# FFN gate/up projections reworked to keep activations stationary and stream weights, with token-major results transposed back and the down projection interleaved

A Trainium2 kernel in Tile, reviewed for correctness before it was run.

## The reference

~~~python
import math
import jax, jax.numpy as jnp
from jax import lax
import numpy as np
D_MODEL = 2048
BATCH = 1
SEQ = 256
DEPTH = 1
MIX_DIM = D_MODEL
RWKV_HEAD = 64
RWKV_DIM = MIX_DIM // 2
RWKV_HEADS = RWKV_DIM // RWKV_HEAD
RWKV_DECAY_LORA = max(32, int(round(1.8 * RWKV_DIM ** 0.5 / 32)) * 32)
RWKV_AAA_LORA = max(32, int(round(1.8 * RWKV_DIM ** 0.5 / 32)) * 32)
RWKV_MV_LORA = max(32, int(round(0.6 * RWKV_DIM ** 0.5 / 32)) * 32)
RWKV_GATE_LORA = max(32, int(round(0.6 * RWKV_DIM ** 0.8 / 32)) * 32)
RWKV_GN_EPS = RWKV_HEAD * 1e-5
RWKV_L2_EPS = 1e-12
GDN_HEAD = 128
GDN_V_DIM = MIX_DIM - RWKV_DIM
GDN_V_HEADS = GDN_V_DIM // GDN_HEAD
GDN_QK_HEADS = GDN_V_HEADS // 2
GDN_QK_DIM = GDN_QK_HEADS * GDN_HEAD
GDN_CONV = 4
GDN_CHUNK = 64
GDN_L2_EPS = 1e-6
GDN_NORM_EPS = 1e-6
D_FF = -(-8 * D_MODEL // (3 * 256)) * 256
NORM_EPS = 1e-5
N_RWKV_IN = 3 * RWKV_DIM + RWKV_DECAY_LORA + RWKV_AAA_LORA + RWKV_GATE_LORA
N_GDN_IN = 2 * GDN_QK_DIM + 2 * GDN_V_DIM + 2 * GDN_V_HEADS
N_IN = N_RWKV_IN + N_GDN_IN
kernel_name = 'hybrid_rwkv7_gdn_trunk'
def split_cols(p, sizes):
    offsets = np.cumsum(np.array(sizes))[:-1].tolist()
    return jnp.split(p, offsets, axis=-1)
def rms_norm(x, w, eps=NORM_EPS):
    x32 = x.astype(jnp.float32)
    y = x32 * lax.rsqrt(jnp.mean(x32 * x32, axis=-1, keepdims=True) + eps)
    return (y * w.astype(jnp.float32)).astype(x.dtype)
def l2_normalize(x, eps):
    x32 = x.astype(jnp.float32)
    return x32 * lax.rsqrt(jnp.sum(x32 * x32, axis=-1, keepdims=True) + eps)
def token_shift_lerp(p, mu):
    prev = jnp.pad(p, ((0, 0), (1, 0), (0, 0)))[:, :-1]
    return p + (prev - p) * mu
def causal_depthwise_conv(x, w):
    K, C = w.shape
    return lax.conv_general_dilated(
        x, w[:, None, :].astype(x.dtype), window_strides=(1,), padding=((K - 1, 0),),
        dimension_numbers=('NWC', 'WIO', 'NWC'), feature_group_count=C)
def rwkv7_recurrence(r, w, k, v, a, b):
    B, T, H, N = r.shape
    def step(S, inp):
        r_t, w_t, k_t, v_t, a_t, b_t = inp
        Sa = jnp.einsum('bhvk,bhk->bhv', S, a_t)
        S = S * w_t[:, :, None, :] + Sa[..., None] * b_t[:, :, None, :] + v_t[..., None] * k_t[:, :, None, :]
        return S, jnp.einsum('bhvk,bhk->bhv', S, r_t)
    xs = tuple(jnp.moveaxis(t, 1, 0) for t in (r, w, k, v, a, b))
    S0 = jnp.zeros((B, H, N, N), jnp.float32)
    _, y = lax.scan(step, S0, xs)
    return jnp.moveaxis(y, 0, 1)
def rwkv7_mixer(p, vres, v_first, mu, w0, w_up, a0, a_up, g_up, k_k, k_a, r_k, ln_w, ln_b):
    B, T, _ = p.shape
    H, N = RWKV_HEADS, RWKV_HEAD
    p = token_shift_lerp(p.astype(jnp.float32), mu)
    r, k, v, wd, ad, gd = split_cols(
        p, (RWKV_DIM, RWKV_DIM, RWKV_DIM, RWKV_DECAY_LORA, RWKV_AAA_LORA, RWKV_GATE_LORA))
    w = -jax.nn.softplus(-(w0 + jnp.tanh(wd) @ w_up)) - 0.5
    decay = jnp.exp(-jnp.exp(w))
    if vres is None:
        v_first = v
    else:
        vd, v_up, v0 = vres
        v = v + (v_first - v) * jax.nn.sigmoid(v0 + vd @ v_up)
    a = jax.nn.sigmoid(a0 + ad @ a_up)
    g = jax.nn.sigmoid(gd) @ g_up
    heads = lambda t: t.reshape(B, T, H, N)
    kk = l2_normalize(heads(k * k_k), RWKV_L2_EPS)
    k = k * (1.0 + (a - 1.0) * k_a)
    r, k, v, a, decay = map(heads, (r, k, v, a, decay))
    y = rwkv7_recurrence(r, decay, k, v, -kk, kk * a)
    mean = jnp.mean(y, axis=-1, keepdims=True)
    var = jnp.mean(jnp.square(y - mean), axis=-1, keepdims=True)
    y = ((y - mean) * lax.rsqrt(var + RWKV_GN_EPS)).reshape(B, T, RWKV_DIM) * ln_w + ln_b
    bonus = (jnp.sum(r * k * r_k, axis=-1, keepdims=True) * v).reshape(B, T, RWKV_DIM)
    return (y + bonus) * g, v_first
def gated_delta_rule_chunked(q, k, v, g, beta):
    B, T, H, dk = q.shape
    dv = v.shape[-1]
    C = GDN_CHUNK
    NC = T // C
    q = l2_normalize(q, GDN_L2_EPS) * (dk ** -0.5)
    k = l2_normalize(k, GDN_L2_EPS)
    def to_chunks(t):
        t = t.reshape((B, NC, C, H) + t.shape[3:])
        return jnp.moveaxis(t, 3, 1)
    q, k, v, g, beta = map(to_chunks, (q, k, v, g, beta))
    g = jnp.cumsum(g, axis=-1)
    idx = jnp.arange(C)
    causal = idx[:, None] >= idx[None, :]
    strict = idx[:, None] > idx[None, :]
    gamma = jnp.exp(jnp.where(causal, g[..., :, None] - g[..., None, :], -jnp.inf))
    k_beta = k * beta[..., None]
    v_beta = v * beta[..., None]
    L = jnp.where(strict, jnp.einsum('bhnid,bhnjd->bhnij', k_beta, k) * gamma, 0.0)
    eye = jnp.eye(C, dtype=L.dtype)
    rhs = jnp.concatenate([v_beta, k_beta * jnp.exp(g)[..., None]], axis=-1)
    sol = lax.linalg.triangular_solve(L + eye, rhs, left_side=True, lower=True, unit_diagonal=True)
    u, w = sol[..., :dv], sol[..., dv:]
    A_qk = jnp.einsum('bhnid,bhnjd->bhnij', q, k) * gamma
    q_g = q * jnp.exp(g)[..., None]
    g_last = g[..., -1]
    k_g = k * jnp.exp(g_last[..., None] - g)[..., None]
    def step(S, inp):
        u_i, w_i, qg_i, kg_i, A_i, gl_i = inp
        v_new = u_i - jnp.einsum('bhck,bhkv->bhcv', w_i, S)
        o = jnp.einsum('bhck,bhkv->bhcv', qg_i, S) + jnp.einsum('bhij,bhjv->bhiv', A_i, v_new)
        S = S * jnp.exp(gl_i)[..., None, None] + jnp.einsum('bhck,bhcv->bhkv', kg_i, v_new)
        return S, o
    xs = tuple(jnp.moveaxis(t, 2, 0) for t in (u, w, q_g, k_g, A_qk, g_last))
    S0 = jnp.zeros((B, H, dk, dv), jnp.float32)
    _, o = lax.scan(step, S0, xs)
    return o.transpose(1, 0, 3, 2, 4).reshape(B, T, H, dv)
def gdn_mixer(p, conv_w, A_log, dt_bias, norm_w):
    B, T, _ = p.shape
    p = p.astype(jnp.float32)
    qkv, z, a, b = split_cols(p, (2 * GDN_QK_DIM + GDN_V_DIM, GDN_V_DIM, GDN_V_HEADS, GDN_V_HEADS))
    qkv = jax.nn.silu(causal_depthwise_conv(qkv, conv_w.astype(jnp.float32)))
    q, k, v = split_cols(qkv, (GDN_QK_DIM, GDN_QK_DIM, GDN_V_DIM))
    rep = GDN_V_HEADS // GDN_QK_HEADS
    q = jnp.repeat(q.reshape(B, T, GDN_QK_HEADS, GDN_HEAD), rep, axis=2)
    k = jnp.repeat(k.reshape(B, T, GDN_QK_HEADS, GDN_HEAD), rep, axis=2)
    v = v.reshape(B, T, GDN_V_HEADS, GDN_HEAD)
    g = -jnp.exp(A_log) * jax.nn.softplus(a + dt_bias)
    beta = jax.nn.sigmoid(b)
    o = gated_delta_rule_chunked(q, k, v, g, beta)
    o = o * lax.rsqrt(jnp.mean(o * o, axis=-1, keepdims=True) + GDN_NORM_EPS) * norm_w
    o = o * jax.nn.silu(z.reshape(B, T, GDN_V_HEADS, GDN_HEAD))
    return o.reshape(B, T, GDN_V_DIM)
def setup_inputs(seed: int = 0) -> dict:
    key = jax.random.key(seed)
    ks = iter(jax.random.split(key, 40))
    L, D, Lv = DEPTH, D_MODEL, DEPTH - 1
    def nrm(shape, scale):
        return jax.random.normal(next(ks), shape, jnp.float32) * scale
    def unif(shape, lo, hi):
        return jax.random.uniform(next(ks), shape, jnp.float32, lo, hi)
    dt = jnp.exp(unif((L, GDN_V_HEADS), math.log(1e-3), math.log(1e-1)))
    return {
        'x': nrm((BATCH, SEQ, D), 1.0),
        'attn_norm_w': 1.0 + nrm((L, D), 0.05),
        'w_in': nrm((L, D, N_IN), D ** -0.5),
        'rwkv_mu': unif((L, N_RWKV_IN), 0.0, 1.0),
        'rwkv_w0': unif((L, RWKV_DIM), -6.0, -0.5),
        'rwkv_w_up': nrm((L, RWKV_DECAY_LORA, RWKV_DIM), 0.1 * RWKV_DECAY_LORA ** -0.5),
        'rwkv_a0': nrm((L, RWKV_DIM), 0.1),
        'rwkv_a_up': nrm((L, RWKV_AAA_LORA, RWKV_DIM), 0.5 * RWKV_AAA_LORA ** -0.5),
        'rwkv_g_up': nrm((L, RWKV_GATE_LORA, RWKV_DIM), RWKV_GATE_LORA ** -0.5),
        'rwkv_k_k': 0.85 + nrm((L, RWKV_DIM), 0.05),
        'rwkv_k_a': 1.0 + nrm((L, RWKV_DIM), 0.05),
        'rwkv_r_k': -0.04 + nrm((L, RWKV_HEADS, RWKV_HEAD), 0.02),
        'rwkv_ln_w': 1.0 + nrm((L, RWKV_DIM), 0.05),
        'rwkv_ln_b': nrm((L, RWKV_DIM), 0.02),
        'vres_down': nrm((Lv, D, RWKV_MV_LORA), D ** -0.5),
        'vres_mu': unif((Lv, RWKV_MV_LORA), 0.0, 1.0),
        'vres_up': nrm((Lv, RWKV_MV_LORA, RWKV_DIM), 0.5 * RWKV_MV_LORA ** -0.5),
        'vres_v0': 1.0 + nrm((Lv, RWKV_DIM), 0.1),
        'gdn_conv_w': nrm((L, GDN_CONV, 2 * GDN_QK_DIM + GDN_V_DIM), 0.5),
        'gdn_A_log': jnp.log(unif((L, GDN_V_HEADS), 1.0, 16.0)),
        'gdn_dt_bias': jnp.log(jnp.expm1(dt)),
        'gdn_norm_w': 1.0 + nrm((L, GDN_HEAD), 0.05),
        'w_out': nrm((L, MIX_DIM, D), MIX_DIM ** -0.5),
        'ffn_norm_w': 1.0 + nrm((L, D), 0.05),
        'ffn_w_gate': nrm((L, D, D_FF), D ** -0.5),
        'ffn_w_up': nrm((L, D, D_FF), D ** -0.5),
        'ffn_w_down': nrm((L, D_FF, D), D_FF ** -0.5),
        'final_norm_w': 1.0 + nrm((D,), 0.05),
    }
def reference(x, attn_norm_w, w_in, rwkv_mu, rwkv_w0, rwkv_w_up, rwkv_a0, rwkv_a_up, rwkv_g_up,
              rwkv_k_k, rwkv_k_a, rwkv_r_k, rwkv_ln_w, rwkv_ln_b, vres_down, vres_mu, vres_up, vres_v0,
              gdn_conv_w, gdn_A_log, gdn_dt_bias, gdn_norm_w, w_out, ffn_norm_w, ffn_w_gate, ffn_w_up,
              ffn_w_down, final_norm_w):
    v_first = None
    for l in range(DEPTH):
        h = rms_norm(x, attn_norm_w[l])
        if l == 0:
            w_cat = w_in[0]
        else:
            w_cat = jnp.concatenate([w_in[l], vres_down[l - 1]], axis=1)
        proj = h @ w_cat
        p_rwkv = proj[..., :N_RWKV_IN]
        p_gdn = proj[..., N_RWKV_IN:N_IN]
        if l == 0:
            vres = None
        else:
            vd = token_shift_lerp(proj[..., N_IN:].astype(jnp.float32), vres_mu[l - 1])
            vres = (vd, vres_up[l - 1], vres_v0[l - 1])
        y_a, v_first = rwkv7_mixer(p_rwkv, vres, v_first, rwkv_mu[l], rwkv_w0[l], rwkv_w_up[l],
                                   rwkv_a0[l], rwkv_a_up[l], rwkv_g_up[l], rwkv_k_k[l], rwkv_k_a[l],
                                   rwkv_r_k[l], rwkv_ln_w[l], rwkv_ln_b[l])
        y_b = gdn_mixer(p_gdn, gdn_conv_w[l], gdn_A_log[l], gdn_dt_bias[l], gdn_norm_w[l])
        y = jnp.concatenate([y_a, y_b], axis=-1).astype(x.dtype)
        x = x + y @ w_out[l]
        h = rms_norm(x, ffn_norm_w[l])
        x = x + (jax.nn.silu(h @ ffn_w_gate[l]) * (h @ ffn_w_up[l])) @ ffn_w_down[l]
    return rms_norm(x, final_norm_w)
_drawn_inputs = setup_inputs
def setup_inputs(seed=0):
    import zlib
    import numpy as np
    out = dict(_drawn_inputs(seed))
    spreads = {}
    factors = {'rwkv_w_up': 8.0,
     'rwkv_a0': 3.628,
     'rwkv_k_k': 4.233,
     'rwkv_k_a': 2.788,
     'rwkv_r_k': 3.46,
     'rwkv_ln_w': 2.842,
     'rwkv_ln_b': 7.611,
     'gdn_norm_w': 2.836}
    for name, (base, spread) in spreads.items():
        noise = np.random.default_rng([zlib.crc32(name.encode()), seed]).standard_normal(out[name].shape)
        drawn = base * np.exp(spread * noise) if base else spread * noise
        out[name] = __import__('jax').numpy.asarray(drawn.astype(out[name].dtype))
    for name, factor in factors.items():
        out[name] = (out[name] * factor).astype(out[name].dtype)
    return out
~~~

## The kernel before

This version passed the check below.

Parts that the change does not touch are left out, as marked.

~~~python
import math
from contextlib import ExitStack
import concourse.bass as bass
import concourse.tile as tile
from concourse import mybir
from concourse.masks import make_identity
from concourse._compat import with_exitstack
F32 = mybir.dt.float32
BF16 = mybir.dt.bfloat16
I32 = mybir.dt.int32
F32R = mybir.dt.float32r
AF = mybir.ActivationFunctionType
ALU = mybir.AluOpType
AX = mybir.AxisListType
P = 128
T = 256
D = 2048
KB = D // P
DFF = 5632
NFB = DFF // P
C = 64
NCH = T // C
DECAY = math.exp(-0.5)
NORM_EPS = 1e-5
GN_EPS = 64 * 1e-5
RL2_EPS = 1e-12
GL2_EPS = 1e-6
GNORM_EPS = 1e-6
VEC = {}
_n = 0
for _name, _w in (("mu_k", 8), ("mu_r", 8), ("mu_v", 8), ("mu_l", 3), ("om", 27), ("w0", 8), ("a0", 8), ("k_k", 8),
                  ("k_a", 8), ("r_k", 8), ("ln_w", 8), ("ln_b", 8), ("conv", 64), ("gnw", 1),
                  ("attn_w", 16), ("ffn_w", 16), ("alog", 1), ("dtb", 1), ("eps", 5), ("half", 1), ("ka2", 8), ("kb2", 8)):
    VEC[_name] = _n
    _n += _w
NVEC = _n
OMU = VEC["om"] - VEC["mu_k"]
HI = 1000000
FIRST = "xwxxxwxxwxx"
RAW, WH, WL = 3, 4, 4
@with_exitstack
def trunk_kernel(ctx, tc, xT, vecs, fnw, w_up, a_up, g_up, w_in, w_ab, w_out, w_gu, w_dn, out):
    nc = tc.nc
    V, S, G, PE, SY = nc.vector, nc.scalar, nc.gpsimd, nc.tensor, nc.sync
    cp_ = ctx.enter_context(tc.tile_pool(name="consts", bufs=1))
    wp = ctx.enter_context(tc.tile_pool(name="weights", bufs=1))
    act = ctx.enter_context(tc.tile_pool(name="act", bufs=4))
    pm = ctx.enter_context(tc.tile_pool(name="pm", bufs=2, space=bass.MemoryType.PSUM))
    dr = ctx.enter_context(tc.tile_pool(name="dr", bufs=1, space=bass.MemoryType.DRAM))
    def hi():
        return tc.high_priority(offset=HI)
    def together(ms, after=(), sync=True):
        kind = mybir.DependencyClass
        for a in after:
            tc.add_manual_dep(ms[0].ins, a.ins.name, mybir.DependencyInfo(kind.Sync, mybir.DependencyReason.DATA),
                              reason="together")
        for a, b in zip(ms, ms[1:]):
            tc.add_manual_dep(b.ins, a.ins.name, mybir.DependencyInfo(kind.NoSync, mybir.DependencyReason.DATA),
                              reason="together")
    def mps(name, tag="mr"):
        return pm.tile([P, 512], F32, tag=tag, name=name)
    vec = cp_.tile([P, NVEC], F32, name="vec")
    with hi():
        SY.dma_start(out=vec, in_=vecs)
    def vc(name, i=0, rows=slice(0, P)):
        c = VEC[name] + i
        return vec[rows, c:c + 1]
    ident = cp_.tile([P, P], F32, name="ident")
    make_identity(nc, ident)
    bones = cp_.tile([P, P], F32, name="bones")
    G.memset(bones, 0.0)
    G.memset(bones[0:64, 0:64], 1.0)
    G.memset(bones[64:128, 64:128], 1.0)
    cmat = cp_.tile([P, P], F32, name="cmat")
    V.scalar_tensor_tensor(cmat, bones, -1.0 / 64, ident, ALU.mult, ALU.add)
    tmask = cp_.tile([P, P], F32, name="tmask")
    G.memset(tmask, 1.0)
# ... lines 78 to 82 left out
    smask = cp_.tile([P, T], BF16, name="smask")
# ... lines 84 to 87 left out
    for i, val in enumerate((NORM_EPS, GN_EPS, RL2_EPS, GL2_EPS, 128 * GL2_EPS)):
        G.memset(eps[:, i:i + 1], val)
    e_norm, e_gn, e_r, e_g, e_q = [eps[:, i:i + 1] for i in range(5)]
    half = vc("half")
    G.memset(half, 0.5)
    cols = lambda n, w=8: vec[:, VEC[n]:VEC[n] + w]
    for n in ("w0", "a0"):
        V.tensor_scalar(cols(n), cols(n), 0.5, None, ALU.mult)
# ... lines 96 to 98 left out
    rstd = cp_.tile([P, T], F32, name="rstd")
    twa = cp_.tile([P, T], F32, name="twa")
    sgd1 = cp_.tile([P, T], F32, name="sgd1")
    sgd2 = cp_.tile([P, T], F32, name="sgd2")
    G.memset(sgd2, 0.0)
    WC = [cp_.tile([P, NCH, 4], F32, name=f"WC{i}") for i in range(2)]
    GS = cp_.tile([P, T], F32, name="GS")
    GT = cp_.tile([P, 2, 104], F32, name="GT")
    egc = cp_.tile([P, 8, NCH], F32, name="egc")
    prs = [cp_.tile([P, 260], F32, name=f"pr{i}") for i in range(2)]
    for pr in prs:
        G.memset(pr[:, 0:4], 0.0)
    def rsqrt(y, xh, tag):
        a = cp_.tile([P, 16], F32, tag=f"rsqrt_{tag}", name="rsqrt", bufs=1)[:, 0:y.shape[1]]
        V.tensor_scalar(y.bitcast(I32), xh.bitcast(I32), -0.5, 1593268703.0, ALU.mult, ALU.add)
        for _ in range(3):
            V.scalar_tensor_tensor(a, y, -1.0, y, ALU.mult, ALU.mult)
            V.tensor_tensor(a, a, xh, ALU.mult)
            V.scalar_tensor_tensor(y, a, 1.5, y, ALU.add, ALU.mult)
    side = []
    class Side:
        def __init__(self, gen):
            self.gen, self.cond, self.done = gen, None, False
            side.append(self)
        def step(self):
            if self.cond is not None:
                if not self.cond():
                    return False
                self.cond = None
            try:
                self.cond = next(self.gen)
            except StopIteration:
                self.done = True
                side.remove(self)
            return True
    def tick():
        for g in list(side):
            while not g.done and g.step():
                pass
    def drain():
        while side:
            assert any([g.step() for g in list(side)])
    first = []
    def load_split(src):
        with hi():
            if first:
                raw = first.pop(0)
            else:
                raw = wp.tile([P, 1024], F32, tag="raw", name="raw", bufs=RAW)
                SY.dma_start(out=raw, in_=src)
            return halves_of(raw, lambda: (wp.tile([P, 512], F32R, tag="wh", name="wh", bufs=WH),
                                           wp.tile([P, 512], F32R, tag="wl", name="wl", bufs=WL)))
    def halves_of(raw, places):
        parts = []
        for h in range(2):
            hs = slice(h * 512, h * 512 + 512)
            wh, wl = places()
            S.activation(wh, raw[:, hs], AF.Copy)
            V.tensor_tensor(wl, raw[:, hs], wh, ALU.subtract)
            parts.append((wh, wl))
        return parts
    def proj(parts, wide=False, tag="pb"):
        ps = pm.tile([P, 512], F32, tag=tag, name="psb")
        for j, (src, rhs) in enumerate(parts):
            products(ps, load_split(src), rhs, j == 0, j == len(parts) - 1, wide)
        return ps
    def products(ps, parts, rhs, first, last, wide=False):
        for k in range(8):
            wh, wl = parts[k // 4]
            ks = slice(k % 4 * P, k % 4 * P + P)
            rt, ri = rhs[k]
            st, sp = first and k == 0, last and k == 7
            if wide:
                PE.matmul(ps, wh[:, ks], rt[:, ri, :], start=st, stop=False)
                PE.matmul(ps[:, T:], wl[:, ks], rt[:, ri, 0:T], start=False, stop=sp)
            else:
                PE.matmul(ps[:, 0:T], wh[:, ks], rt[:, ri, 0:T], start=st, stop=False)
                PE.matmul(ps[:, 0:T], wh[:, ks], rt[:, ri, T:], start=False, stop=False)
                PE.matmul(ps[:, 0:T], wl[:, ks], rt[:, ri, 0:T], start=False, stop=sp)
            tick()
    prn = [0]
    def evac_norm(ps):
        prn[0] += 1
        pr = prs[prn[0] % 2]
        V.tensor_tensor(pr[:, 4:260], ps[:, 0:T], rstd, ALU.mult)
        return pr
    def evac_shift(ps, mu, out):
        with hi():
            pr = evac_norm(ps)
            S.activation(out, pr[:, 4:260], AF.Copy, scale=vec[:, mu + OMU:mu + OMU + 1])
            V.scalar_tensor_tensor(out, pr[:, 3:259], vec[:, mu:mu + 1], out, ALU.mult, ALU.add)
        return pr
    def split(hi_ap, lo_ap, src, scale=None):
        if scale is None:
            S.activation(hi_ap, src, AF.Copy)
            V.tensor_tensor(lo_ap, src, hi_ap, ALU.subtract)
        else:
            S.activation(hi_ap, src, AF.Copy, scale=scale)
            V.scalar_tensor_tensor(lo_ap, src, scale, hi_ap, ALU.mult, ALU.subtract)
    xT4 = xT.rearrange("p (k t) -> p k t", k=KB)
    rp = tc.alloc_tile_pool(name="rp", bufs=1)
    gp = tc.alloc_tile_pool(name="gp", bufs=1, side="right")
    xs = []
    xraw = rp.tile([P, KB, T], F32, tag="AT1", name="xraw")
    ssb = rp.tile([P, 4, 2, T], F32, tag="bkn1", name="ssb")
    w_first = [w_in[0], w_in[1], w_ab]
    with hi():
        nx = 0
        for c in FIRST:
            if c == "x":
                SY.dma_start(out=xraw[:, nx:nx + 2, :], in_=xT4[:, nx:nx + 2, :])
                nx += 2
            else:
                raw = wp.tile([P, 1024], F32, tag="raw", name="raw", bufs=RAW)
                for cs in (slice(0, 512), slice(512, 1024)) if not first else (slice(0, 1024),):
                    SY.dma_start(out=raw[:, cs], in_=w_first[len(first)][0][:, cs])
                first.append(raw)
    def split_x(q):
        with hi():
            t = act.tile([P, 4, 2 * T], F32R, tag="act", name=f"xs{q}")
            for k in range(4):
                split(t[:, k, 0:T], t[:, k, T:], xraw[:, 4 * q + k, :], vc("attn_w", 4 * q + k))
            xs.append(t)
    ps_first = [mps("psb", tg) for tg in ("mc", "mg", "mc")]
    for q in range(2):
        for i in range(3):
            if not xs:
                split_x(0)
            parts = load_split(w_first[i][q])
            if len(xs) < 4:
                split_x(len(xs))
            products(ps_first[i], parts, [(xs[2 * q + k // 4], k % 4) for k in range(8)], q == 0, q == 1)
    late = cp_.tile([P, 1], F32, name="late")
    V.tensor_scalar(late, xs[3][:, 3, 511:512], 0.0, 0.0, ALU.min, ALU.max)
    ps = mps("ps_ss")
    for q in range(4):
        qs = slice(4 * q, 4 * q + 4)
        sqx = rp.tile([P, 4, T], F32, tag=("ar1", "UV1")[q % 2], name=f"sqx{q}")
        S.activation(sqx, xraw[:, qs, :], AF.Square, bias=late)
        V.tensor_tensor(ssb[:, q], sqx[:, 0:2, :], sqx[:, 2:4, :], ALU.add)
        if q:
            G.tensor_tensor(ssb[:, 0], ssb[:, 0], ssb[:, q], ALU.add)
    together([PE.matmul(ps[:, 0:T], half.to_broadcast([P, P]), ssb[:, 0, m, :], start=(m == 0), stop=(m == 1))
              for m in range(2)])
    S.activation(rstd, ps[:, 0:T], AF.Sqrt, bias=e_norm, scale=2.0 / D)
    V.reciprocal(rstd, rstd)
    xk = [(xs[k // 4], k % 4) for k in range(KB)]
    def proj_in(cb):
        return proj([(w_in[cb, q], xk[8 * q:8 * q + 8]) for q in range(2)])
    def sigmoid(o, x):
        S.activation(o, x, AF.Tanh, scale=0.5)
        V.tensor_scalar(o, o, 0.5, 0.5, ALU.mult, ALU.add)
    pl = rp.tile([P, 2, T], F32, tag="kt", name="pl", bufs=2)
# ... lines 252 to 256 left out
    pl2 = rp.tile([P, T], F32, tag="al1", name="pl2")
# ... lines 258 to 262 left out
    gu = rp.tile([P, T], F32, tag="i4", name="gu")
    V.tensor_scalar(gu[ra, :], pr[ra, 4:260], vc("dtb", 0, ra), None, ALU.add)
    inv_busy = [False]
    def tri_inverse(ip, load_blocks, load_bd, store, dst, nm, psk, sign=1):
        yield lambda: not inv_busy[0]
        inv_busy[0] = True
        A = ip.tile([P, 32, 32], F32, tag="i1", name=f"A_{nm}")
        load_blocks(A)
        Bd = ip.tile([P, 8, 32], F32, tag="i5", name=f"Bd_{nm}")
        load_bd(Bd)
        X = ip.tile([P, 16, 32], F32, tag="i2", name=f"X_{nm}")
# ... lines 274 to 277 left out
        tmp = ip.tile([P, 16, 32], F32, tag="i3", name=f"tmp_{nm}")
        yield None
        for j in range(31):
            n, m = 31 - j, j // 2 + 1
            V.tensor_tensor(tmp[:, 0:m, 0:n], X[:, 0:m, j:j + 1].to_broadcast([P, m, n]),
                             A[:, j:j + 1, j + 1:32].to_broadcast([P, m, n]), ALU.mult)
            V.tensor_tensor(X[:, 0:m, j + 1:32], X[:, 0:m, j + 1:32], tmp[:, 0:m, 0:n],
                            ALU.add if sign > 0 else ALU.subtract)
            if j % 4 == 3:
                yield None
        sX = dr.tile([2, 32, 32, 32], F32, name=f"sX_{nm}")
        for h in range(2):
            SY.dma_start(out=sX.rearrange("b u (c h) i -> h (b u) c i", h=2)[h], in_=X[h * 64:h * 64 + 64])
        st = ip.tile([P, 2, 8, 32], F32, tag="i3", name=f"st_{nm}")
        for b in range(2):
            SY.dma_start(out=st[:, b], in_=sX[b].rearrange("(g q) m j -> (q m) g j", q=4))
        for x in range(2):
            for b in range(2):
                store(x, b, sX[b, x * 16:x * 16 + 16].rearrange("u c i -> c u i"))
        Fd = ip.tile([P, 8, 32], F32, tag="i6", name=f"Fd_{nm}")
        tn = ip.tile([P, 8, 32], F32, tag="i4", name=f"tn_{nm}")
# ... lines 299 to 320 left out
    def prep(hf):
        pool = (gp, rp)[hf]
        lw = rp.tile([P, 512], F32, tag="lw", name=f"lw{hf}")
# ... lines 324 to 326 left out
        ar = pool.tile([P, 4, NCH, 2, C], F32, tag=f"ar{hf}", name=f"ar{hf}")
        AT = pool.tile([P, 2, 4, NCH, P], F32, tag=f"AT{hf}", name=f"AT{hf}")
        bkn = pool.tile([P, 4, NCH, P], F32, tag=f"bkn{hf}", name=f"bkn{hf}")
        UV = pool.tile([P, NCH, 4, P], F32, tag=f"UV{hf}", name=f"UV{hf}")
        G.memset(UV[0:64, 0], 0.0)
        sA = dr.tile([64, 2, 16, 64], F32, name=f"sA{hf}")
        def c4(ap):
            return ap.rearrange("p (c t) -> p c t", c=NCH)
        for gr in range(2):
# ... lines 336 to 340 left out
            sq = rp.tile([P, 2, T], F32, tag="sq2", name=f"sq{hf}{gr}")
# ... lines 342 to 349 left out
            for pi in range(2):
                f = hf * 4 + gr * 2 + pi
                ts = slice(pi * T, pi * T + T)
                cum = rp.tile([P, T], F32, tag=f"cum{pi}", name=f"cum{hf}{gr}{pi}")
                a = rp.tile([P, T], F32, tag=f"al{pi}", name=f"al{hf}{gr}{pi}")
# ... lines 355 to 366 left out
            rs = rp.tile([P, 16], F32, tag="rs", name=f"rs{hf}{gr}")
            Es = []
            for pi in range(2):
                E = rp.tile([P, NCH, C + 1], F32, tag=f"E{pi}", name=f"E{hf}{gr}{pi}")
# ... lines 371 to 377 left out
            rb_ = rp.tile([P, 8, C], F32, tag="bk", name=f"rb{hf}{gr}")
# ... lines 379 to 386 left out
            for pi in range(2):
# ... lines 388 to 392 left out
                bk = rp.tile([P, NCH, 2, C], F32, tag="bk", name=f"bk{hf}{p}")
# ... lines 394 to 443 left out
    def chain(hf):
# ... lines 445 to 457 left out
        def load_bd(Bd):
            for q in range(4):
                qs = slice(q * 32, q * 32 + 32)
                SY.dma_start(out=Bd[qs], in_=sAu[0:32, :, 32:64].rearrange("j (g q) t -> q j g t", q=4)[q])
        def store(x, b, src):
            SY.dma_start(out=ar[x * 64 + b * 32:x * 64 + b * 32 + 32, :, :, 0, b * 32:b * 32 + 32]
                         .rearrange("j p c t -> j (p c) t"), in_=src)
        yield from tri_inverse(rp, load_blocks, load_bd, store, lambda x, q: ar[x * 64:x * 64 + 32, :, q, 0, 32:64],
                               f"r{hf}", "mc")
        Yt = rp.tile([P, 2, 512], F32, tag="Yt", name=f"Yt{hf}")
        rsy = rp.tile([P, 112], F32, tag="rso", name=f"rsy{hf}")
        St = None
        RR = rp.tile([P, 4, C], F32, tag="i4", name=f"RR{hf}")
        for ch in range(NCH):
# ... lines 472 to 490 left out
            if ch < NCH - 1:
# ... lines 492 to 495 left out
                Sn = rp.tile([P, 4, C], F32, tag=f"St{ch % 2}", name=f"St{hf}{ch}")
# ... lines 497 to 528 left out
        yl = pool.tile([P, 2048], F32, tag=f"UV{hf}", name=f"yl{hf}")
# ... lines 530 to 534 left out
        for gr in range(2):
# ... lines 536 to 538 left out
            cen = rp.tile([P, 2, T], F32, tag="SB", name=f"cen{hf}{gr}")
# ... lines 540 to 556 left out
    def rwkv_stream(hf):
        for gr in range(2):
            for i, (d, mu, tag, nb) in enumerate(((kt, "mu_k", "kt", 2), (rt, "mu_r", "rt", 2), (vt, "mu_v", "vt", 4))):
                f = hf * 4 + gr * 2
                t = rp.tile([P, 2, T], F32, tag=tag, name=f"{tag}{hf}{gr}", bufs=nb)
# ... lines 562 to 576 left out
    def gdn_gates():
        def t8(nm):
            return rp.tile([P, T], F32, tag={"g_e": "cum0", "g_s": "cum1", "g_s2": "al0", "g_p": "al1"}[nm], name=nm)[ra, :]
# ... lines 580 to 604 left out
    kT = gp.tile([P, 4, T], F32, tag="kT", name="kT")
    qT = gp.tile([P, 4, T], F32, tag="qT", name="qT")
    GTn = cp_.tile([P, 2, 8], F32, name="GTn")
# ... lines 608 to 610 left out
    nq, nk, ck = [cp_.tile([P, 8], F32, name=n) for n in ("nq", "nk", "ck")]
    sel = cp_.tile([64, 8], F32R, name="sel")
    V.tensor_tensor(sel, ident[0:64, 0:8], ident[0:64, 32:40], ALU.add)
    def gdn_stream():
# ... lines 615 to 619 left out
        for i in range(4):
            st = rp.tile([P, 2, T], F32, tag=("kt", "rt")[i % 2], name="csv", bufs=2)
# ... lines 622 to 624 left out
    def gdn_v():
        yield lambda: ("q", 0) in stage
        big = gp.tile([P, 4096], F32, tag="AT0", name="vnknSg")
# ... lines 628 to 643 left out
    def gdn():
# ... lines 645 to 652 left out
        GSr = rp.tile([64, T], F32R, tag="lw", name="GSr")
# ... lines 654 to 678 left out
        big = gp.tile([P, 2048], F32, tag="ar0", name="gates")
# ... lines 680 to 698 left out
        for hd in range(4):
# ... lines 700 to 707 left out
            km = rp.tile([P, 2, P], F32, tag="sq2", name="km")
# ... lines 709 to 726 left out
        kq = gp.tile([P, 4, 2, 256], F32, tag="bkn0", name="kq")
        sG = dr.tile([P, 16, C], F32, name="sG")
# ... lines 729 to 734 left out
        TT = gp.tile([P, 16, C], F32, tag="qT", name="TTg")
# ... lines 736 to 744 left out
        def load_bd(Bd):
            for q in range(4):
                qs = slice(q * 32, q * 32 + 32)
                for x in range(2):
                    SY.dma_start(out=Bd[qs, x * 4:x * 4 + 4],
                                in_=sG[x * 64:x * 64 + 32, :, 32:64].rearrange("j (g q) t -> q j g t", q=4)[q])
        def store(x, b, src):
            bs = slice(b * 32, b * 32 + 32)
            SY.dma_start(out=TT[x * 64 + b * 32:x * 64 + b * 32 + 32, :, bs], in_=src)
        TTq = TT.rearrange("p (g q) t -> p q g t", q=4)
        yield from tri_inverse(rp, load_blocks, load_bd, store,
                               lambda x, q: TTq[x * 64:x * 64 + 32, q, :, 32:64], "g", "mg", -1)
        yield lambda: "vn" in stage
        rsg = gp.tile([P, 48], F32, tag="rsg", name="rsg")
        junk = rp.tile([P, P], F32, tag="E0", name="junk")
        news = []
        for ch in range(NCH):
# ... lines 762 to 766 left out
            if ch:
                mk = []
                for i in range(2):
                    ps = mps("psK", "mr")
                    psK.append(ps)
                    for j in range(2):
                        hd = 2 * i + j
                        mk.append(PE.matmul(ps[:, j * 256:j * 256 + 256], kq[:, hd, cp, x * P:x * P + P],
                                            Sg[:, 2 * hd:2 * hd + 2, :].rearrange("p h f -> p (h f)"),
                                            start=True, stop=True))
                together(mk, news)
                for h in range(8):
                    ready.append(V.scalar_tensor_tensor(vn[rows, cp, h, :],
                                                        psK[h // 4][rows, h % 4 * P:h % 4 * P + P],
                                                        GT[rows, cp, 96 + h:97 + h], vn[rows, cp, h, :],
                                                        ALU.mult, ALU.add))
                yield None
            psU = mps("psUg", "mg")
            u3 = psU.rearrange("p (h f) -> p h f", h=4)
            together([PE.matmul(u3[h % 2 * 64:h % 2 * 64 + 64, h // 2, :], TT[rows, 2 * h + cp, :],
                                vn[rows, cp, h, :], start=True, stop=True) for h in range(8)], ready)
            if ch < NCH - 1:
                for m in range(2):
                    V.tensor_tensor(vs[rows, m::2, :], u3[m * 64:m * 64 + 64],
                                     GT[rows, cp, m:8:2][:, :, None].to_broadcast([64, 4, P]), ALU.mult)
            ready = [S.copy(vn[rows, cp, m::2, :], u3[m * 64:m * 64 + 64]) for m in range(2)]
            yield None
            mo, news = [], []
            if ch < NCH - 1:
                psS = [mps("psSg", tg) for tg in ("mc", "mg")]
                for hd in range(4):
                    mo.append(PE.matmul(psS[hd // 2][:, hd % 2 * 256:hd % 2 * 256 + 256], kn[rows, cp, hd, :],
                                        vs[rows, 2 * hd:2 * hd + 2, :].rearrange("p h f -> p (h f)"),
                                        start=True, stop=True))
                for i in range(2):
                    if ch == 0:
                        news.append(S.copy(Sg[:, 4 * i:4 * i + 4, :].rearrange("p h f -> p (h f)"), psS[i]))
                    else:
                        for j in range(4):
                            h = 4 * i + j
                            news.append(V.scalar_tensor_tensor(Sg[:, h, :], Sg[:, h, :], egc[:, h, ch:ch + 1],
                                                               psS[i][:, j * P:j * P + P], ALU.mult, ALU.add))
            psO = mps("psOg", "mg")
            o3 = psO.rearrange("p (h f) -> p h f", h=4)
            for h in range(8):
                mo.append(PE.matmul(o3[h % 2 * 64:h % 2 * 64 + 64, h // 2, :], gam[rows, h, cp, :],
                                    vn[rows, cp, h, :], start=True, stop=True))
            together(mo, ready)
            for m in range(2):
                S.activation(vn[rows, cp, m::2, :], o3[m * 64:m * 64 + 64], AF.Copy, scale=-1.0)
            for h in range(8 if ch else 0):
                V.scalar_tensor_tensor(vn[rows, cp, h, :], psK[h // 4][rq, h % 4 * P:h % 4 * P + P],
                                        GTn[rq, cp, h:h + 1], vn[rows, cp, h, :], ALU.mult, ALU.add)
            if x:
                ss, rs, xh = [rsg[:, o + 8 * cp:o + 8 * cp + 8] for o in (0, 16, 32)]
                for h in range(8):
                    S.activation(junk, vn[:, cp, h, :], AF.Square,
                                 accum_out=ss[:, h:h + 1])
                V.scalar_tensor_tensor(xh.rearrange("p (h x) -> p h x", x=2), ss.rearrange("p (h x) -> p h x", x=2),
                                       0.5 / 128, nq[:, cp::2, None].to_broadcast([P, 4, 2]), ALU.mult, ALU.add)
                rsqrt(rs, xh, "g")
                for h in range(8):
                    S.activation(vn[:, cp, h, :], vn[:, cp, h, :], AF.Copy, scale=rs[:, h:h + 1])
            yield None
        for i in range(4):
            yield lambda: i in zs
            ps = mps("ps_og", "mg")
            for m in range(2):
                for cp in range(2):
                    PE.transpose(ps[:, (2 * m + cp) * P:(2 * m + cp) * P + P], vn[:, cp, 2 * i + m, :], ident)
            V.scalar_tensor_tensor(yg[:, 2 * i:2 * i + 2, :].rearrange("p h t -> p (h t)"), ps, vc("gnw"),
                                    zs[i].rearrange("p h t -> p (h t)"), ALU.mult, ALU.mult)
# ... lines 839 to 849 left out
    for i in range(4):
        z = rp.tile([P, 2, T], F32, tag=("kt", "rt")[i % 2], name="zs", bufs=2)
        for m in range(2):
            ps = proj_in(42 + 2 * i + m)
            with hi():
                V.tensor_tensor(z[:, m, :], ps[:, 0:T], rstd, ALU.mult)
                if m:
                    S.activation(z, z, AF.Silu)
        zs[i] = z
    drain()
    yg = gout[-1]
    x2 = rp.tile([P, KB, T], F32, tag="AT1", name="x2")
    SY.dma_start(out=x2, in_=xT4)
    ys = []
    for src in (yR[0], yR[1], yg[:, 0:4, :], yg[:, 4:8, :]):
        t = act.tile([P, 4, 2 * T], F32R, tag="act", name="ys")
        split(t[:, :, 0:T], t[:, :, T:], src)
        ys.append(t)
    yk = [(ys[k // 4], k % 4) for k in range(KB)]
    gp.release()
    fp = tc.alloc_tile_pool(name="fp", bufs=1, side="right")
    x2s = []
    ssa = fp.tile([P, 2, T], F32, tag="ssa", name="ssa")
    for q in range(2):
        for kb in range(KB):
            ps = proj([(w_out[kb, q], yk[8 * q:8 * q + 8])])
            with hi():
                V.tensor_tensor(x2[:, kb, :], x2[:, kb, :], ps[:, 0:T], ALU.add)
            if q == 0:
                continue
            if kb % 4 == 0:
                pool, tag = ((rp, "ar1"), (rp, "bkn1"), (rp, "UV1"), (act, "act"))[kb // 4]
                x2s.append(pool.tile([P, 4, 2 * T], F32R, tag=tag, name=f"x2s{kb // 4}"))
            with hi():
                split(x2s[-1][:, kb % 4, 0:T], x2s[-1][:, kb % 4, T:], x2[:, kb, :], vc("ffn_w", kb))
            if kb == 1:
                S.activation(ssa, x2[:, 0:2, :], AF.Square)
            elif kb % 2:
                sq = fp.tile([P, 2, T], F32, tag="sq2", name="sq2", bufs=2)
                S.activation(sq, x2[:, kb - 1:kb + 1, :], AF.Square)
                V.tensor_tensor(ssa, ssa, sq, ALU.add)
    rstd2 = fp.tile([P, T], F32, name="rstd2")
    ps = mps("ps_ss2")
    for h in range(2):
        PE.matmul(ps[:, 0:T], half.to_broadcast([P, P]), ssa[:, h, :], start=(h == 0), stop=(h == 1))
    S.activation(rstd2, ps[:, 0:T], AF.Sqrt, bias=e_norm, scale=2.0 / D)
    V.reciprocal(rstd2, rstd2)
    acc = fp.tile([P, 2, D], F32, name="acc")
    wbc = fp.tile([P, D], F32, name="wbc")
    G.dma_start(out=wbc, in_=fnw.to_broadcast([P, D]))
    x2k = [(x2s[k // 4], k % 4) for k in range(KB)]
    def gate_up(c0, n):
        h = act.tile([P, 4, 2 * T], F32R, tag="act", name=f"h{c0}")
        for i in range(n):
            pair = []
            for m in range(2):
                ps = proj([(w_gu[c0 + i, m, q], x2k[8 * q:8 * q + 8]) for q in range(2)], True)
                with hi():
                    tb = fp.tile([P, T], F32, tag=("tg", "tu")[m], name="tb", bufs=2)
                    S.activation(tb, ps[:, T:], AF.Copy)
                    V.tensor_tensor(tb, ps[:, 0:T], tb, ALU.add)
                    V.tensor_tensor(tb, tb, rstd2, ALU.mult)
                    pair.append(tb)
            with hi():
                sg, tb = pair
                S.activation(sg, sg, AF.Silu)
                V.tensor_tensor(sg, sg, tb, ALU.mult)
                split(h[:, i, 0:T], h[:, i, T:], sg)
            last_gate[0] = sg
            b = c0 + i - NFB + 16
            if 0 <= b < 8:
                i_, hf = b % 4, b // 4
                raw = rp.tile([P, 1024], F32, tag="i1", name="raw_end")
                SY.dma_start(out=raw, in_=w_dn[NFB - 4 + i_, hf])
                wend[i_, hf] = halves_of(raw, own)
        return h
    nbank = [0]
    def wend_slots():
        one = ["lw", "SB", "sq2", "bk", "i3"] + ["kt", "rt"] * 2 + ["vt"] * 4
        bufs = {"kt": 2, "rt": 2, "vt": 4}
        def places():
            x2w = rp.tile([P, 8, 512], F32R, tag="AT1", name="wend")
            for i in range(8):
                yield x2w[:, i, :]
            w = act.tile([P, 4, 2 * T], F32R, tag="act", name="wend")
            for i in range(4):
                yield w[:, i, :]
            w = rp.tile([P, 2, 512], F32R, tag="Yt", name="wend")
            yield w[:, 0, :]
            yield w[:, 1, :]
            for t in one:
                yield rp.tile([P, 512], F32R, tag=t, name="wend", bufs=bufs.get(t, 1))
            for i in range(6):
                yield fp.tile([P, 512], F32R, tag=("wend", "sq2")[i // 4], name="wend", bufs=(4, 2)[i // 4])
        g = places()
        return lambda: (next(g), next(g))
    def down(c0, n, h):
        for hf in range(2):
            banks = []
            for b in range(4):
                banks.append(mps("psd", ("mr", "mc", "mg")[nbank[0] % 3]))
                nbank[0] += 1
            for i in range(n):
                parts = load_split(w_dn[c0 + i, hf])
                for tb in range(2):
                    hh = h[:, i, tb * P:tb * P + P]
                    hl = h[:, i, T + tb * P:T + tb * P + P]
                    for st, w in ((hh, 0), (hh, 1), (hl, 0)):
                        for cg in range(2):
                            PE.matmul(banks[tb * 2 + cg], st, parts[cg][w],
                                      start=(i == 0 and w == 0 and st is hh), stop=(i == n - 1 and st is hl))
            for tb in range(2):
                for cg in range(2):
                    cs = slice(hf * 1024 + cg * 512, hf * 1024 + cg * 512 + 512)
                    with hi():
                        V.tensor_tensor(acc[:, tb, cs], acc[:, tb, cs], banks[tb * 2 + cg], ALU.add)
    units = [(c, 4) for c in range(0, NFB, 4)]
    own, wend, last_gate = wend_slots(), {}, [None]
    hc = [gate_up(*units[0])]
    for tb in range(2):
        for q in range(4):
            ps = mps("ps_xn", ("mr", "mc")[q % 2])
            for k in range(4):
                PE.transpose(ps[:, k * P:k * P + P], x2[:, 4 * q + k, tb * P:tb * P + P], ident)
            S.copy(acc[:, tb, q * 512:q * 512 + 512], ps)
    for c in range(len(units) - 1):
        hc.append(gate_up(*units[c + 1]))
        down(*units[c], hc.pop(0))
    h, n = hc.pop(0), 4
    fin = fp.tile([P, 512], F32, tag="ssa", name="fin")
    ssq = fp.tile([P, 2, 5], F32, name="ssq")
    s1 = fp.tile([P, 2], F32, name="s1")
    with hi():
        S.activation(s1[:, 0:1], last_gate[0][:, 0:1], AF.Sqrt, bias=e_norm, scale=0.0)
    for tb in range(2):
        pieces = [(0, 512), (512, 512), (1024, 512)] + [[(1536, 512)], [(1536, 256), (1792, 256)]][tb]
        for j, (c0, w) in enumerate(pieces):
            ps = mps("psd", ("mr", "mc", "mg")[nbank[0] % 3])[:, 0:w]
            nbank[0] += 1
            for i in range(n):
                hh, hl = [h[:, i, o + tb * P:o + tb * P + P] for o in (0, T)]
                wh, wl = [part[:, c0 % 512:c0 % 512 + w] for part in wend[i, c0 // 1024][c0 // 512 % 2]]
                PE.matmul(ps, hh, wh, start=(i == 0), stop=False)
                PE.matmul(ps, hh, wl, start=False, stop=False)
                PE.matmul(ps, hl, wh, start=False, stop=(i == n - 1))
            a = acc[:, tb, c0:c0 + w]
            V.tensor_tensor(a, a, ps, ALU.add)
            S.activation(fin[:, 0:w], a, AF.Square, accum_out=ssq[:, tb, j:j + 1])
            if j < 2:
                V.tensor_tensor(a, a, wbc[:, c0:c0 + w], ALU.mult)
        s = s1[:, tb:tb + 1]
        V.tensor_reduce(s, ssq[:, tb, 0:len(pieces)], AX.X, ALU.add)
        S.activation(s, s, AF.Sqrt, bias=e_norm, scale=1.0 / D)
        V.reciprocal(s, s)
        rows = slice(tb * P, tb * P + P)
        for j, (c0, w) in enumerate(((0, 256), (1024, 256), (256, 512), (1280, 512), (768, 256), (1792, 256))):
            cs = slice(c0, c0 + w)
            a = acc[:, tb, cs]
            if c0 < 1024:
                S.activation(a, a, AF.Copy, scale=s)
            else:
                V.scalar_tensor_tensor(a, a, s, wbc[:, cs], ALU.mult, ALU.mult)
            (SY, S)[j % 2].dma_start(out=out[rows, cs], in_=a)
    fp.release()
    rp.release()
def layout(inputs):
# ... lines 1016 to 1018 left out
    f32 = np.float32
    o["xT"] = np.ascontiguousarray(g["x"][0].reshape(T, KB, P).transpose(2, 1, 0)).reshape(P, KB * T)
    vec = np.zeros((P, NVEC), f32)
    def put(name, v):
# ... lines 1023 to 1041 left out
    def tiles(m):
        k, n = m.shape[0] // 1024, m.shape[1] // P
        return np.ascontiguousarray(m.reshape(k, 8, P, n, P).transpose(3, 0, 2, 1, 4)).reshape(n, k, P, 1024)
    cols = [w[:, 3072:3328]]
    for i in range(4):
        for base in (1024, 0, 2048):
            cols.append(w[:, base + 256 * i:base + 256 * i + 256])
    cols.append(w[:, 3360:6432])
    m = np.concatenate(cols, 1)
    o["w_in"] = tiles(m)
# ... lines 1052 to 1056 left out
    o["w_out"] = tiles(g["w_out"][0])
    gu = np.stack([g["ffn_w_gate"][0].reshape(D, NFB, P), g["ffn_w_up"][0].reshape(D, NFB, P)], 2).reshape(D, 2 * DFF)
    o["w_gu"] = tiles(gu).reshape(NFB, 2, 2, P, 1024)
    o["w_dn"] = np.ascontiguousarray(g["ffn_w_down"][0].reshape(NFB, P, 2, 1024).transpose(0, 2, 1, 3))
    return o
_INS = ["xT", "vecs", "fnw", "w_up", "a_up", "g_up", "w_in", "w_ab", "w_out", "w_gu", "w_dn"]
def kernel(**inputs):
# ... lines 1064 to 1066 left out
    arrays = {f"in_{k}": np.ascontiguousarray(v) for k, v in layout(inputs).items()}
    nc = bacc.Bacc("TRN2", target_bir_lowering=False, num_devices=1)
    args = [nc.dram_tensor(f"in_{k}", arrays[f"in_{k}"].shape, F32, kind="ExternalInput").ap() for k in _INS]
    out = nc.dram_tensor("out", (T, D), F32, kind="ExternalOutput").ap()
    with tile.TileContext(nc, schedule_with_timeline_sim=True) as tc:
        trunk_kernel(tc, *args, out)
    r = run_bass_kernel_spmd(nc, [arrays], core_ids=[0])
    return r.results[0]["out"].reshape(1, T, D)
~~~

## The change

The gate and up products now use 128-token blocks of the normalised input as the stationary operand and stream 512 weight columns (four feature blocks) per matmul. The results therefore come out with tokens on partitions, so the RMS factor becomes a per-partition scalar that folds into the Silu and into the final multiply. Four PE transposes per bank turn the product back to feature-major and split it into high and low parts for the down projection. The two halves of the previous unit's down projection are placed between gate, up and transpose so that PE always has independent work, and the transposes of `x2` ride along in the first gate.

~~~diff
--- before.py
+++ after.py
@@ -138,24 +138,27 @@
     def drain():
         while side:
             assert any([g.step() for g in list(side)])
     first = []
-    def load_split(src):
+    def load_split(src, by_k=False):
         with hi():
             if first:
                 raw = first.pop(0)
             else:
                 raw = wp.tile([P, 1024], F32, tag="raw", name="raw", bufs=RAW)
-                SY.dma_start(out=raw, in_=src)
+                SY.dma_start(out=raw.rearrange("p (c f) -> p c f", c=4) if by_k else raw, in_=src)
             return halves_of(raw, lambda: (wp.tile([P, 512], F32R, tag="wh", name="wh", bufs=WH),
-                                           wp.tile([P, 512], F32R, tag="wl", name="wl", bufs=WL)))
-    def halves_of(raw, places):
+                                           wp.tile([P, 512], F32R, tag="wl", name="wl", bufs=WL)), by_k)
+    def halves_of(raw, places, by_k=False):
         parts = []
+        r4 = raw.rearrange("p (c k f) -> p k c f", c=4, k=2)
         for h in range(2):
-            hs = slice(h * 512, h * 512 + 512)
             wh, wl = places()
-            S.activation(wh, raw[:, hs], AF.Copy)
-            V.tensor_tensor(wl, raw[:, hs], wh, ALU.subtract)
+            src, oh, ol = raw[:, h * 512:h * 512 + 512], wh, wl
+            if by_k:
+                src, oh, ol = r4[:, h], wh.rearrange("p (c f) -> p c f", c=4), wl.rearrange("p (c f) -> p c f", c=4)
+            S.activation(oh, src, AF.Copy)
+            V.tensor_tensor(ol, src, oh, ALU.subtract)
             parts.append((wh, wl))
         return parts
     def proj(parts, wide=False, tag="pb"):
         ps = pm.tile([P, 512], F32, tag=tag, name="psb")
@@ -887,42 +890,67 @@
             elif kb % 2:
                 sq = fp.tile([P, 2, T], F32, tag="sq2", name="sq2", bufs=2)
                 S.activation(sq, x2[:, kb - 1:kb + 1, :], AF.Square)
                 V.tensor_tensor(ssa, ssa, sq, ALU.add)
-    rstd2 = fp.tile([P, T], F32, name="rstd2")
+    rstd2 = fp.tile([P, 2], F32, name="rstd2")
     ps = mps("ps_ss2")
-    for h in range(2):
-        PE.matmul(ps[:, 0:T], half.to_broadcast([P, P]), ssa[:, h, :], start=(h == 0), stop=(h == 1))
-    S.activation(rstd2, ps[:, 0:T], AF.Sqrt, bias=e_norm, scale=2.0 / D)
+    for tb in range(2):
+        for h in range(2):
+            PE.matmul(ps[:, tb:tb + 1], ssa[:, h, tb * P:tb * P + P], half, start=(h == 0), stop=(h == 1))
+    S.activation(rstd2, ps[:, 0:2], AF.Sqrt, bias=e_norm, scale=2.0 / D)
     V.reciprocal(rstd2, rstd2)
     acc = fp.tile([P, 2, D], F32, name="acc")
     wbc = fp.tile([P, D], F32, name="wbc")
     G.dma_start(out=wbc, in_=fnw.to_broadcast([P, D]))
     x2k = [(x2s[k // 4], k % 4) for k in range(KB)]
-    def gate_up(c0, n):
+    def gate_up(c0, m, tag="pb", beside=None):
+        banks = [pm.tile([P, 512], F32, tag=tag, name="psq") for _ in range(2)]
+        for q in range(2):
+            for kk in range(4):
+                parts = load_split(w_gu[c0:c0 + 4, m, q, :, kk * 256:kk * 256 + 256].rearrange("c p f -> p c f"), True)
+                for kx in range(2):
+                    k = 8 * q + 2 * kk + kx
+                    t, ri = x2k[k]
+                    for tb in range(2):
+                        xh, xl = [t[:, ri, o + tb * P:o + tb * P + P] for o in (0, T)]
+                        wh, wl = parts[kx]
+                        PE.matmul(banks[tb], xh, wh, start=(k == 0), stop=False)
+                        PE.matmul(banks[tb], xh, wl, start=False, stop=False)
+                        last = PE.matmul(banks[tb], xl, wh, start=False, stop=(k == KB - 1))
+                if beside and kk % 2:
+                    beside(2 * q + kk // 2, last)
+        b = c0 + 2 * m - NFB + 8
+        for i_, hf in [(x % 4, x // 4) for x in (b, b + 1, b + 4, b + 5)] if 0 <= b < 4 else []:
+            raw = rp.tile([P, 1024], F32, tag="i1", name="raw_end")
+            SY.dma_start(out=raw, in_=w_dn[NFB - 4 + i_, hf])
+            wend[i_, hf] = halves_of(raw, own)
+        return banks
+    def gate(c0, beside=None):
+        banks = gate_up(c0, 0, beside=beside)
+        sg = [fp.tile([P, 512], F32, tag="tg", name="sg", bufs=2) for _ in range(2)]
+        with hi():
+            for tb in range(2):
+                S.activation(sg[tb], banks[tb], AF.Silu, scale=rstd2[:, tb:tb + 1])
+        last_gate[0] = sg[1]
+        return sg
+    def up(c0, sg, tag="pb"):
+        banks = gate_up(c0, 1, tag)
+        with hi():
+            for tb in range(2):
+                V.scalar_tensor_tensor(sg[tb], banks[tb], rstd2[:, tb:tb + 1], sg[tb], ALU.mult, ALU.mult)
+        return sg
+    def turn(c0, sg):
         h = act.tile([P, 4, 2 * T], F32R, tag="act", name=f"h{c0}")
-        for i in range(n):
-            pair = []
-            for m in range(2):
-                ps = proj([(w_gu[c0 + i, m, q], x2k[8 * q:8 * q + 8]) for q in range(2)], True)
-                with hi():
-                    tb = fp.tile([P, T], F32, tag=("tg", "tu")[m], name="tb", bufs=2)
-                    S.activation(tb, ps[:, T:], AF.Copy)
-                    V.tensor_tensor(tb, ps[:, 0:T], tb, ALU.add)
-                    V.tensor_tensor(tb, tb, rstd2, ALU.mult)
-                    pair.append(tb)
+        for b in range(2):
+            ps = mps("psT", ("mr", "mc", "mg")[nbank[0] % 3])
+            nbank[0] += 1
+            for i in range(2):
+                for tb in range(2):
+                    o = i * T + tb * P
+                    PE.transpose(ps[:, o:o + P], sg[tb][:, (2 * b + i) * P:(2 * b + i) * P + P], ident)
             with hi():
-                sg, tb = pair
-                S.activation(sg, sg, AF.Silu)
-                V.tensor_tensor(sg, sg, tb, ALU.mult)
-                split(h[:, i, 0:T], h[:, i, T:], sg)
-            last_gate[0] = sg
-            b = c0 + i - NFB + 16
-            if 0 <= b < 8:
-                i_, hf = b % 4, b // 4
-                raw = rp.tile([P, 1024], F32, tag="i1", name="raw_end")
-                SY.dma_start(out=raw, in_=w_dn[NFB - 4 + i_, hf])
-                wend[i_, hf] = halves_of(raw, own)
+                p3, hs = ps.rearrange("p (i t) -> p i t", i=2), slice(2 * b, 2 * b + 2)
+                split(h[:, hs, 0:T], h[:, hs, T:], p3)
         return h
     nbank = [0]
     def wend_slots():
         one = ["lw", "SB", "sq2", "bk", "i3"] + ["kt", "rt"] * 2 + ["vt"] * 4
@@ -942,41 +970,50 @@
             for i in range(6):
                 yield fp.tile([P, 512], F32R, tag=("wend", "sq2")[i // 4], name="wend", bufs=(4, 2)[i // 4])
         g = places()
         return lambda: (next(g), next(g))
-    def down(c0, n, h):
-        for hf in range(2):
-            banks = []
-            for b in range(4):
-                banks.append(mps("psd", ("mr", "mc", "mg")[nbank[0] % 3]))
-                nbank[0] += 1
-            for i in range(n):
-                parts = load_split(w_dn[c0 + i, hf])
-                for tb in range(2):
-                    hh = h[:, i, tb * P:tb * P + P]
-                    hl = h[:, i, T + tb * P:T + tb * P + P]
-                    for st, w in ((hh, 0), (hh, 1), (hl, 0)):
-                        for cg in range(2):
-                            PE.matmul(banks[tb * 2 + cg], st, parts[cg][w],
-                                      start=(i == 0 and w == 0 and st is hh), stop=(i == n - 1 and st is hl))
+    def down(c0, h, hf, between=None):
+        n = 4
+        banks = []
+        for b in range(4):
+            banks.append(mps("psd", ("mr", "mc", "mg")[nbank[0] % 3]))
+            nbank[0] += 1
+        for i in range(n):
+            parts = load_split(w_dn[c0 + i, hf])
             for tb in range(2):
-                for cg in range(2):
-                    cs = slice(hf * 1024 + cg * 512, hf * 1024 + cg * 512 + 512)
-                    with hi():
-                        V.tensor_tensor(acc[:, tb, cs], acc[:, tb, cs], banks[tb * 2 + cg], ALU.add)
-    units = [(c, 4) for c in range(0, NFB, 4)]
+                hh = h[:, i, tb * P:tb * P + P]
+                hl = h[:, i, T + tb * P:T + tb * P + P]
+                for st, w in ((hh, 0), (hh, 1), (hl, 0)):
+                    for cg in range(2):
+                        PE.matmul(banks[tb * 2 + cg], st, parts[cg][w],
+                                  start=(i == 0 and w == 0 and st is hh), stop=(i == n - 1 and st is hl))
+            if between and i == 1:
+                between()
+        for tb in range(2):
+            for cg in range(2):
+                cs = slice(hf * 1024 + cg * 512, hf * 1024 + cg * 512 + 512)
+                with hi():
+                    V.tensor_tensor(acc[:, tb, cs], acc[:, tb, cs], banks[tb * 2 + cg], ALU.add)
+    units = list(range(0, NFB, 4))
     own, wend, last_gate = wend_slots(), {}, [None]
-    hc = [gate_up(*units[0])]
-    for tb in range(2):
-        for q in range(4):
-            ps = mps("ps_xn", ("mr", "mc")[q % 2])
-            for k in range(4):
-                PE.transpose(ps[:, k * P:k * P + P], x2[:, 4 * q + k, tb * P:tb * P + P], ident)
-            S.copy(acc[:, tb, q * 512:q * 512 + 512], ps)
-    for c in range(len(units) - 1):
-        hc.append(gate_up(*units[c + 1]))
-        down(*units[c], hc.pop(0))
-    h, n = hc.pop(0), 4
+    def turn_x2(i, before):
+        tb, ps = i // 2, [mps("ps_xn", t) for t in ("mr", "mc")]
+        q0 = i % 2 * 2
+        ms = [PE.transpose(ps[q][:, k * P:k * P + P], x2[:, 4 * (q0 + q) + k, tb * P:tb * P + P], ident)
+              for q in range(2) for k in range(4)]
+        together([before] + ms)
+        for q in range(2):
+            S.copy(acc[:, tb, (q0 + q) * 512:(q0 + q) * 512 + 512], ps[q])
+    sg = gate(units[0], turn_x2)
+    h = turn(units[0], up(units[0], sg, "mg"))
+    for c, c1 in zip(units, units[1:]):
+        sg = gate(c1)
+        down(c, h, 0)
+        up(c1, sg)
+        ahead = []
+        down(c, h, 1, lambda: ahead.append(turn(c1, sg)))
+        h = ahead[0]
+    n = 4
     fin = fp.tile([P, 512], F32, tag="ssa", name="fin")
     ssq = fp.tile([P, 2, 5], F32, name="ssq")
     s1 = fp.tile([P, 2], F32, name="s1")
     with hi():
~~~

## The check

The check is the build for the chip, then a run in the instruction-level simulator with its race detector on. The run must end, and the outputs must be finite and agree with the reference within bounds. The ways it can end:

A. it passes
B. a data race: two accesses to the same memory (SBUF, PSUM or DRAM) that nothing orders, a PSUM bank conflict among them
C. a semaphore race: a wait that different increments can meet, or an increment or clear that is not ordered with a wait and can change what the wait sees
D. deadlock or hang: instructions wait on each other for ever, whether the build finds the cycle, the simulator stops, or the run times out
E. NaN or inf turns up in an output or on the way
F. wrong values: finite, but they differ from the reference by more than the check allows
G. a read of memory that was never written or still holds another tile's data, or an access out of bounds
H. the build refuses the kernel: no space, an operand or instruction that the hardware rules do not allow, or a check of the builder such as low-precision accumulation
I. the chip stops the program with an error

## The review, before the run

**Weight layout.** `tiles` stores `[n, q, p, k*128+f]`. The new source `w_gu[c0:c0 + 4, m, q, :, kk * 256:kk * 256 + 256]` becomes `[p, c, 256]`, which is two k-blocks for each of four feature blocks. `r4` views raw as `p k c f`, so `r4[:, h]` is k-block `8q+2kk+h` with columns `c*128+f`. `k = 8 * q + 2 * kk + kx` selects the matching `x2k[k]`. The shapes `[P,4,128]` agree on both sides of the copy and the subtract. `first` is empty by this point, so the by_k path always issues its own DMA.

**Accumulation.** Each of the two banks gets 16×3 matmuls. `start` is set only on the first at k=0, and `stop` only on the last `xl, wh` at k=15. The three split products are the same as before. Operands are still F32R outputs of ScalarE or VectorE.

**rstd2.** `ssa[:, h, tb*P:...]` is stationary and `half` is moving, giving 0.5·sum per token in column `tb`; scale 2/D then gives the mean. Both groups share one bank, and the Trainium skill's PSUM page says a start clears written-bits for the whole bank. Group tb=0 has finished both matmuls before tb=1 starts, and clearing leaves its data in place. Reordering would hurt, but Tile orders same-bank pairs within one tensor, and all four matmuls become ready on the same `ssa` write.

**Banks.** There are four tags with two slots each.
- `pb`: gate takes both, Silu empties them, up takes both, and the multiply empties them.
- First unit: up uses `mg`×2, turn uses mr and mc, and `nbank` is 2.
- Each trip: down half 0 takes 4, half 1 takes 4, turn takes 2. While half 1 is open, its four banks plus turn's two are six consecutive entries of a cycle of three. That is exactly two per tag for every starting residue, so no tag needs a third slot.
- `turn_x2` takes one `mr` and one `mc` per call, freed by `S.copy`. The indices `2*q + kk//2` are 0..3, which covers tb 0..1 and all four 512-column groups of `acc`.

**SBUF slots.**
- `act` has 4 slots: `x2s[3]`, the current h, the next h, and the `wend` tile. At c0=36 the live set is x2s3, h32, wend, h36; next it is x2s3, h36, wend, h40. Four fit.
- `tg` has 2 slots and both belong to one `sg`. The next gate's Silu waits on the previous turn's transposes, which come earlier and depend only on earlier work.
- `AT1`: `x2` is last read by `turn_x2` in unit 0, long before `wend` takes the slot at c0=36.

**End weights.** `b = c0 + 2*m - NFB + 8` is 0 and 2 at c0=36 and out of range at c0=40. The pairs are x in {0,1,4,5} and {2,3,6,7}, so all eight entries are loaded. They need 32 of the 33 places the generator offers.

**Transposes.** `sg[tb]` block `2b+i` goes to column `i*T+tb*P`. The view `p3` is `[feature, i, token]`, matching `h[:, 2b:2b+2, 0:T]` and down's `w_dn[c0+i]`. The subtract reads one PSUM input, within the one-PSUM-input limit.

**Order and aliases.** The Silu output is overwritten in place by up's multiply, and transposes are traced after it. The lambda with `turn(c1, sg)` runs inside the same trip. The final `h` is turn(40). `last_gate` reads a finite, still-owned tile with scale 0.0. `together([before] + ms)` only adds forward edges on PE, so there is no cycle.

**Numerics.** Silu(g·rstd)·(u·rstd) equals the reference, since `ffn_w` is already in `x2s`. Fp32 transposes against `ident` were already in use.

The place that deserves the least trust is the six-bank peak during down half 1, where the count has no slack. Next are the one-column fp32 matmuls for `rstd2` and the use of transpose results in `together`, which rest on builder behaviour not shown here.

A 0.88, B 0.01, C 0.01, D 0.03, E 0.01, F 0.02, G 0.01, H 0.03, I 0.00

Forecast: A.

## The result

The version passed the check. It also gave the right result on a Trainium2 chip.

## Which parts matter

Each of these was run through the same check:

- the change without its part at lines 148 to 157 (from `SY.dma_start(out=raw, in_=src)`) of the kernel before: gave wrong values ("output 0 (1, 256, 2048): relative error 4.020e-01 (under 2e-2 is asked for); farthest at (0, 163, 1541): -1.0054948329925537 for 0.9755765795707703")
- the change without its part at lines 891 to 895 (from `rstd2 = fp.tile([P, T], F32, name="rstd2")`) of the kernel before: gave wrong values ("output 0 (1, 256, 2048): relative error 1.330e-01 (under 2e-2 is asked for); farthest at (0, 58, 479): -0.1536388099193573 for 0.7705806493759155")

## Why

**Weight grouping.** One load is `w_gu[c0:c0 + 4, m, q, :, kk * 256:kk * 256 + 256]`. In `raw` that leaves four feature blocks, each with two k-blocks side by side. A matmul over 512 columns needs one k-block from all four feature blocks. The view `r4 = raw.rearrange("p (c k f) -> p k c f", c=4, k=2)` picks that out, and `halves_of` writes it as `c*128+f`. `k = 8 * q + 2 * kk + kx` then names the matching activation block.

The run without this part decides its weight. With the old halves, `parts[0]` would hold blocks 0 and 1 with both k-blocks each. A single `xh` would then multiply weights of two different k-blocks. That version ran and gave a relative error of 4.020e-01. The run removes the shaped DMA destination and the regrouping together, so it does not separate them.

**The RMS factor.** Tokens now lie on partitions, so the factor must be one scalar per partition. `PE.matmul(ps[:, tb:tb + 1], ssa[:, h, tb * P:tb * P + P], half, ...)` gives half the sum of squares per token, and `scale=2.0 / D` turns it into the mean. With the old part, `rstd2` has tokens along the columns and the same row on every partition. `rstd2[:, tb:tb + 1]` would then scale a whole token block by the factor of token 0 or token 1. That run gave 1.330e-01, finite and with no complaint about shape.

**Two groups in one bank.** Both `rstd2` columns share a PSUM bank. The Trainium skill's page "PSUM — Partial Sum Buffer" says a start clears the written-bits of the bank in the quadrants written, but not the data. The loop has `tb` outside and `h` inside, so column 0 is complete before column 1 starts. With the loops swapped, column 1's start would clear column 0's bits and column 0's second product would overwrite its first (not run).

**Bank count.** Half 1 of `down` takes four entries of the cycle mr, mc, mg, and `turn` takes two more while those four are open. Six consecutive entries give two per tag, which is what `bufs=2` holds. If the two slots of a tag are taken in turn, each of these tiles reuses the slot of the tile six places earlier. For `turn` those are the last two banks of half 0, emptied by `acc` adds that stand earlier in the code. A third transpose bank inside `between` would need a slot held by half 1. That slot is released only by adds after half 1's remaining matmuls (not run).

**SBUF reuse.** `act` has four slots. At unit 36 they hold `x2s[3]`, the `h` of unit 32, the `wend` tile and the new `h`; at unit 40 the `h` of 32 is no longer needed. The two `tg` slots are one `sg` pair. The next Silu reuses them after `turn`'s transposes, which come earlier in the code.

**Tail weights.** `b` is 0 and 2 at `c0` = 36 and out of range elsewhere, so all eight `wend` entries are made. They use 32 of 33 places.

**What is not settled.** No run removes the interleaving, the `together` edges or the tail indexing, so their safety rests on the pass and on the counts above.

## On a chip

This version also gave the right result on a Trainium2 chip, so nothing that the simulator left open showed there; how many runs that covers is not shown. The Trainium skill's page "SBUF — State Buffer" says a chip takes an operand's partitions from dim 0 alone, and the new views `p c f` and `p k c f` keep partitions in dim 0, so they do not meet that difference.

## The review in hindsight

The forecast was right. Two steps carried it, and the runs that leave a part out show that the parts they examined are needed. One matched `r4[:, h]` with `k = 8 * q + 2 * kk + kx`. The other read `rstd2` as a per-token column whose scale gives the mean.

The bank count was also worked out with numbers, for every starting residue of `nbank`, instead of being assumed from the pool size. It counted the entries per tag; the matching step, which earlier tile gives up each slot and whether its reader stands earlier in the code, was left implicit. Nothing in the result turned on that.

The place it trusted least, the six-bank peak, is sound by the count and held in the passing run, though no run leaves it out or varies it.

## What to carry to other kernels

When a matmul's stationary and moving operands are exchanged, follow every factor that was applied per column or per row: a norm factor left in the old layout can still slice to a legal `[P, 1]` operand and give finite wrong values, as the run at 1.330e-01 shows. When a load packs several blocks, write out the column order at the source, in the raw tile and at the matmul, because a wrong grouping can build and run too. For two accumulation groups in one PSUM bank and the same quadrants, check that one group ends before the other's start clears the written-bits.
